# A change to a kernel

A Trainium2 kernel in raw Bass. Each change is traced through the code before it is run; then its result is given, and at the end why.

## The inputs

From the reference program:

~~~python
D_MODEL = 2048
BATCH = 1
SEQ = 256
DEPTH = 2
MEM_LEN = 256
N_MIXERS = 2
HEAD_DIM = 128
MIX_WIDTH = D_MODEL
CROSS_HEADS = 4
CROSS_WIDTH = CROSS_HEADS * HEAD_DIM
TOK_WIDTH = MIX_WIDTH - CROSS_WIDTH
CONV_WIDTH = 3
DIFF_HEAD_DIM = 64
DIFF_HEADS = TOK_WIDTH // (2 * DIFF_HEAD_DIM)
IN_WIDTH = 3 * TOK_WIDTH + CROSS_WIDTH + MIX_WIDTH
ROPE_THETA = 10000.0
RMS_EPS = 1e-6
Q_BLOCK = 128
NEG_BIG = -1e30
N_CONV_LAYERS = (DEPTH + 1) // 2
N_DIFF_LAYERS = DEPTH // 2
kernel_name = "hybrid_shortconv_diffattn_memxattn"
_drawn_inputs = setup_inputs
def setup_inputs(seed: int = 0) -> dict:
    key = jax.random.key(seed)
    ks = jax.random.split(key, 14)
    f32 = jnp.float32
    x = jax.random.normal(ks[0], (BATCH, SEQ, D_MODEL), f32)
    mem = jax.random.normal(ks[1], (BATCH, MEM_LEN, D_MODEL), f32)
    offsets = jax.random.randint(ks[2], (BATCH, 1), 0, 1024, dtype=jnp.int32)
    positions = offsets + jnp.arange(SEQ, dtype=jnp.int32)[None, :]
    pre_norm = 1.0 + 0.05 * jax.random.normal(ks[3], (DEPTH, D_MODEL), f32)
    post_norm = 1.0 + 0.05 * jax.random.normal(ks[4], (DEPTH, D_MODEL), f32)
    mem_norm = 1.0 + 0.05 * jax.random.normal(ks[5], (DEPTH, D_MODEL), f32)
    w_in = jax.random.normal(ks[6], (DEPTH, D_MODEL, IN_WIDTH), f32) * D_MODEL ** -0.5
    w_kv_mem = jax.random.normal(ks[7], (DEPTH, D_MODEL, 2 * CROSS_WIDTH), f32) * D_MODEL ** -0.5
    w_out = jax.random.normal(ks[8], (DEPTH, MIX_WIDTH, D_MODEL), f32) * MIX_WIDTH ** -0.5
    conv_w = jax.random.normal(ks[9], (N_CONV_LAYERS, TOK_WIDTH, CONV_WIDTH), f32) * CONV_WIDTH ** -0.5
    diff_lambda = 0.1 * jax.random.normal(ks[10], (N_DIFF_LAYERS, 4, DIFF_HEAD_DIM), f32)
    diff_subln = 1.0 + 0.05 * jax.random.normal(ks[11], (N_DIFF_LAYERS, 2 * DIFF_HEAD_DIM), f32)
    return {"x": x, "mem": mem, "positions": positions, "pre_norm": pre_norm,
            "post_norm": post_norm, "mem_norm": mem_norm, "w_in": w_in,
            "w_kv_mem": w_kv_mem, "w_out": w_out, "conv_w": conv_w,
            "diff_lambda": diff_lambda, "diff_subln": diff_subln}
def setup_inputs(seed=0):
    import zlib
    import numpy as np
    out = dict(_drawn_inputs(seed))
    spreads = {}
    factors = {'mem_norm': 8.0, 'diff_lambda': 4.473, 'diff_subln': 8.0}
    for name, (base, spread) in spreads.items():
        noise = np.random.default_rng([zlib.crc32(name.encode()), seed]).standard_normal(out[name].shape)
        drawn = base * np.exp(spread * noise) if base else spread * noise
        out[name] = __import__('jax').numpy.asarray(drawn.astype(out[name].dtype))
    for name, factor in factors.items():
        out[name] = (out[name] * factor).astype(out[name].dtype)
    return out
~~~

## The kernel

This version passes the check below. Parts that the changes do not touch are left out, as marked.

~~~python
import math
import numpy as np
import concourse.bass as bass
from concourse import mybir
D_MODEL, SEQ, MEM_LEN, DEPTH = 2048, 256, 256, 2
HEAD_DIM, CROSS_HEADS, DIFF_DIM, CONV_WIDTH = 128, 4, 64, 3
CROSS_WIDTH = CROSS_HEADS * HEAD_DIM
TOK_WIDTH = D_MODEL - CROSS_WIDTH
ROPE_THETA, RMS_EPS, NEG_BIG = 10000.0, 1e-6, -1e30
P = 128
KT = D_MODEL // P
TT = SEQ // P
BCOLS = 256
ACOLS = 512
UNIT = 1024
SLOTS = 4
B_UNITS = KT * BCOLS // UNIT
A_UNITS = KT * ACOLS // UNIT
B_KT = KT // B_UNITS
K_KT = UNIT // CROSS_WIDTH
A_KT = KT // A_UNITS
PAIRS = TOK_WIDTH // BCOLS
QM_COL = 3 * TOK_WIDTH
GATE_COL = QM_COL + CROSS_WIDTH
XGATE_COL = GATE_COL + TOK_WIDTH
OUT0_ORDER = [0, 2, 4, 6, 12, 14, 8, 10]
# ... lines 27 to 33 stand in the diff
PI_BELOW = 3.1415925
G_KM0, U_KM0 = 0, 0
G_VM0, U_VM0 = 2, 8
G_QM0, U_QM0 = 3, 16
G_XG0, U_XG0 = 5, 24
# ... lines 39 to 53 left out
    def __init__(self, eng, sem, base=0):
        self.eng, self.sem, self.base, self.n = eng, sem, base, 0
# ... lines 56 to 62 left out
def build(nc, x_in, mem_in, positions, pre_norm, post_norm, mem_norm, w_in, w_kv_mem, w_out,
# ... lines 64 to 73 left out
    XB = sb("memT_split", [P, KT, 2 * MEM_LEN], f32r)
    L1 = nc.alloc_sbuf_tensor_at("layer1_area", [P, KT * 2 * MEM_LEN], f32, offset=xb_at).ap()
    xres = sb("x_residual", [P, TT, D_MODEL])
    s_at = -(-nc.sbuf_base // 32) * 32
    S = sb("stage_area", [P, 2 * D_MODEL])
# ... lines 79 to 82 left out
    kmT = sb("kmT", [P, CROSS_HEADS, MEM_LEN])
    vm = sb("vm", [P, MEM_LEN // P, CROSS_WIDTH])
    qmT_at = -(-nc.sbuf_base // 32) * 32
    qmT = sb("qmT", [P, CROSS_HEADS, SEQ])
    area = sb("layer0_area", [P, D_MODEL + 4])
    small = sb("small_terms", [P, 2, 256])
    xgate = sb("cross_gate0", [P, CROSS_HEADS, SEQ])
    ident = sb("ident", [P, P])
# ... lines 91 to 93 left out
    mem_rstd_row = sb("mem_rstd_row", [P, MEM_LEN])
    gT = sb("normT", [P, 2 * DEPTH * KT])
    cols = sb("columns", [P, 104])
    mem_raw = S.rearrange("p (t d) -> p t d", t=TT)
    y_all = S.rearrange("p (t d) -> p t d", t=TT)
    V = S[:, 0:TT * TOK_WIDTH].rearrange("p (t d) -> p t d", t=TT)
    tanh1 = S[:, 3072:3584].rearrange("p (c t) -> p c t", c=2)
    br1 = S[:, 3584:4096].rearrange("p (c t) -> p c t", c=2)
# ... lines 102 to 109 stand in the diff
    vm_hi, vm_lo = ([f[:, 1024 * i:1024 * (i + 1)].rearrange("p (m e) -> p m e", m=MEM_LEN // P) for f in free]
                    for i in range(2))
    kmT_lo = sb_at("kmT_lo", [P, CROSS_HEADS, MEM_LEN], kmT_at)
    qmT_lo = sb_at("qmT_lo", [P, CROSS_HEADS, SEQ], qmT_at)
    crossT1 = L1[:, 7168:8192].rearrange("p (h t) -> p h t", h=CROSS_HEADS)
    def l1(at):
        return L1[:, at:at + 512]
    qT, qrot, kT, krot = l1(0), l1(512), l1(1024), l1(1536)
    sgate = [l1(2048).rearrange("p (c t) -> p c t", c=2), l1(2560).rearrange("p (c t) -> p c t", c=2)]
    prob = L1[:, 3072:4608].rearrange("p (h m k) -> p h m k", h=2, m=2)
    probT = L1[:, 4608:5376].rearrange("p (h k) -> p h k", h=2)
    prob_blocks = prob[:, :, 1, :]
    QUADRANTS = [(a, b) for a in range(4) for b in range(4)]
# ... lines 123 to 126 left out
    sq_junk = gpost.rearrange("p (t d) -> p t d", t=TT)
    xin = area[:, 0:512].rearrange("p (c t) -> p c t", c=2)
    val0 = area[:, 512:1024].rearrange("p (c t) -> p c t", c=2)
    def rows(a):
        return a.rearrange("p (t c) -> p t c", t=TT)
    def in_rows(a):
        return a.rearrange("p (c t) -> p t c", t=TT)
    xres_flat = xres.rearrange("p t d -> p (t d)")
    tap_slots = [xres_flat[:, 1536 * i:1536 * (i + 1)] for i in range(2)]
    x_rows, tanh_rows = rows(xres_flat[:, 3072:4096]), rows(area[:, 0:1024])
    u_rows, u_before, u_part, b_rows = (rows(S[:, 1024 * i:1024 * (i + 1)]) for i in range(4))
# ... lines 138 to 144 left out
    mem_rstd, x_rstd, y_rstd, both_rstd = cols[:, 4:6], cols[:, 6:8], cols[:, 8:10], cols[:, 4:8]
# ... lines 146 to 153 left out
    ps = nc.alloc_psum_tensor("psum", [P, 8, 512], f32).ap()
    def banks(s):
        return ps[:, 2 * s:2 * s + 2, :]
    score = ps[:, 4:8, :].rearrange("p (m b) c -> p m b c", b=2)
    score1 = score[:, :, 0, :].rearrange("p m (h k) -> p m h k", h=2)
    score0 = score[:, :, 1, 0:256].rearrange("p m (h k) -> p m h k", h=2)
    def sem(name):
        return nc.alloc_semaphore(name)
# ... lines 162 to 167 left out
    x_loaded, misc_loaded = [sem(f"x_loaded{i}") for i in range(TT)], sem("misc_loaded")
    x_again = sem("x_loaded_again")
    mem_rows_loaded, pre_rows_loaded = sem("mem_norm_loaded"), sem("pre_norm_loaded")
    unit_begun = [sem(f"unit{n}_first_half") for n in range(2)]
# ... lines 172 to 177 stand in the diff
    y_squared, y_taken = sem("y_squared"), sem("y_taken")
    ident_step, const_ready = sem("ident_step"), sem("const_ready")
    tr_done, tr_hi, tr_lo = sem("tr_done"), sem("tr_hi"), sem("tr_lo")
# ... lines 181 to 186 left out
    km_ready = sem("km_ready")
    xkeys_hi, xqueries_hi, xkeys_lo, xqueries_lo = (sem("xkeys_hi"), sem("xqueries_hi"), sem("xkeys_lo"),
                                                    sem("xqueries_lo"))
# ... lines 190 to 196 stand in the diff
    rope_done, s_done, max_ready, exp_done = sem("rope_done"), sem("score_done"), sem("max_ready"), sem("exp_done")
    w_ready, blocks_turned, wt_ready = sem("weights_ready"), sem("weight_blocks_turned"), sem("weightsT_ready")
# ... lines 199 to 206 left out
    def _(sp):
        def unit(u, slot, dst, src):
            if not isinstance(u, int) or u >= SLOTS:
                sp.wait_ge(lo_ready, u - SLOTS + 1)
            sp.dma_start(dst, src).then_inc(raw_loaded[slot], 16)
        def column_group(u, w, col, at={}):
            w = w.rearrange("(k p) n -> p k n", p=P)
            for n in range(B_UNITS):
                if n in at:
                    at[n]()
                unit(u + n, n % SLOTS, raw[:, n % SLOTS, :].rearrange("p (k c) -> p k c", k=B_KT),
                     w[:, B_KT * n:B_KT * (n + 1), bass.ds(col, BCOLS)])
        def row_group(u, w, col, order):
            w = w.rearrange("(k p) n -> p k n", p=P)
            for n, k in enumerate(order):
                unit(u + n, n % SLOTS, raw[:, n % SLOTS, :].rearrange("p (k c) -> p k c", k=A_KT),
                     w[:, k:k + A_KT, col:col + ACOLS])
# ... lines 224 to 226 left out
        def load_mem(i):
            part = slice(2 * P * i, 2 * P * (i + 1))
            sp.dma_start(mem_raw[:, :, part], mem_v[:, :, part]).then_inc(mem_loaded[i], 16)
        def load_x(t):
            sp.dma_start(xres[:, t, :], x_v[:, t, :]).then_inc(x_loaded[t], 16)
        def load_rest():
            sp.dma_start(cols[:, 0:2], rope_consts).then_inc(misc_loaded, 16)
            sp.dma_start(subg_raw, diff_subln[0].rearrange("(p a) -> p a", a=1)).then_inc(misc_loaded, 16)
        def first_keys(w):
            w = w.rearrange("(k p) n -> p k n", p=P)[:, :, 0:CROSS_WIDTH]
            for n in range(2):
                load_mem(n)
                sp.dma_start(raw[:, n, 0:CROSS_WIDTH], w[:, 2 * n, :]).then_inc(unit_begun[n], 16)
                sp.dma_start(raw[:, n, CROSS_WIDTH:], w[:, 2 * n + 1, :]).then_inc(raw_loaded[n], 16)
# ... lines 241 to 259 left out
        def shift_tokens(j):
            sp.wait_ge(bank_free, G_MIX + 4 * j + 2)
            for first, last in ((0, 112), (112, P - 1)):
                sp.dma_start(u_before[first + 1:last + 1, :, :], u_rows[first:last, :, :]).then_inc(u_shifted, 16)
# ... lines 264 to 268 left out
        for g in range(4):
            row_group(U_OUT0 + A_UNITS * g, w_out[0], ACOLS * g, OUT0_ORDER)
        memory(1, U_KM1)
        for i in range(2):
            column_group(U_QM1 + B_UNITS * i, w_in[1], QM_COL + BCOLS * i)
        for g in range(3):
            row_group(U_V + A_UNITS * g, w_in[1], 2 * TOK_WIDTH + ACOLS * g, in_order)
        def swap_halves(G, src, dst, loaded):
            sp.wait_ge(bank_free, G + 1)
            for b in range(4):
                o = 32 * (b ^ 1)
                sp.dma_start(dst[32 * b:32 * b + 32, :], src[o:o + 32, :]).then_inc(loaded, 16)
        def pair(p, first=False):
            for g, col in enumerate((0, TOK_WIDTH, GATE_COL)):
                column_group(p * (3 * B_UNITS) + (U_PAIR + B_UNITS * g), w_in[1], p * BCOLS + col)
                if g == 0 and not first:
                    swap_halves(p * 3 + (G_PAIR - 2), kT, krot, krot_loaded)
            swap_halves(p * 3 + G_PAIR, qT, qrot, qrot_loaded)
        pair(0, first=True)
        with sp.Fori(1, PAIRS) as p:
            pair(p)
        column_group(U_XG1, w_in[1], XGATE_COL)
        swap_halves(G_PAIR + 3 * PAIRS - 2, kT, krot, krot_loaded)
        column_group(U_XG1 + B_UNITS, w_in[1], XGATE_COL + BCOLS)
        for g in range(4):
            row_group(U_OUT1 + A_UNITS * g, w_out[1], ACOLS * g, OUT1_ORDER)
        out_v = out[0].rearrange("(p t) d -> p t d", p=P)
# ... lines 296 to 302 stand in the diff
        nc.gpsimd.memset(mask, 0.0).then_inc(ident_step, 1)
        nc.gpsimd.memset(ones, 1.0).then_inc(const_ready, 1)
        pool.wait_ge(ident_step, 2)
        nc.gpsimd.affine_select(out=ident, in_=ident, compare_op=ALU.not_equal, fill=1.0, base=0,
# ... lines 307 to 312 stand in the diff
        def first_bank_wait(G):
            if not isinstance(G, int) or G >= 2:
                pe.wait_ge(bank_free, G - 1)
        def column_group(G, u, s, X, x_steps=None, at={}):
            first_bank_wait(G)
            for n in range(B_UNITS):
                if n in at:
                    at[n]()
                if x_steps is not None:
                    pe.wait_ge(tr_lo, x_steps + 2 * (n + 1))
                pe.wait_ge(lo_ready, u + n + 1)
                hi = whi[:, n % SLOTS, :].rearrange("p (k c) -> p k c", k=B_KT)
                lo = wlo[:, n % SLOTS, :].rearrange("p (k c) -> p k c", k=B_KT)
                for k in range(B_KT):
                    kt = B_KT * n + k
                    for c in range(2):
                        o = banks(s)[:, c, :]
                        mm(o, hi[:, k, P * c:P * (c + 1)], X[:, kt, :], start=kt == 0, stop=False)
                        last = mm(o[:, SEQ:], lo[:, k, P * c:P * (c + 1)], X[:, kt, 0:SEQ],
                                  start=False, stop=kt == KT - 1)
                last.then_inc(unit_done, 1)
        def first_keys(X):
            def k_tile(n, k, tiles):
# ... lines 336 to 338 left out
                for c in tiles:
                    mm(ps[:, c, :], hi[:, P * c:P * (c + 1)], X[:, kt, :], start=kt == 0, stop=False)
# ... lines 341 to 363 left out
        def row_group(G, u, s, X, order, before=None, at={}, half_first=False):
# ... lines 365 to 368 left out
            for n, tiles in steps:
# ... lines 370 to 377 left out
                for k in range(A_KT):
                    for t in tiles:
# ... lines 380 to 383 left out
                        first, final = n == 0 and k == 0, n == len(order) - 1 and k == A_KT - 1
# ... lines 385 to 389 left out
                elif n == A_UNITS - 1:
                    last.then_inc(half_done, 1)
        def turn(n, src, ready=None):
# ... lines 393 to 398 left out
            for k in range(2):
                kt = 2 * (n % STEPS) + k
                for t in range(TT):
                    last = nc.tensor.transpose(ps[:, 4 + n % 4, 256 * k + P * t:256 * k + P * (t + 1)],
                                               src[:, t, P * kt:P * (kt + 1)], ident)
            last.then_inc(tr_done, 1)
        def cross_scores(l):
            pe.wait_ge(xkeys_lo, l + 1)
            pe.wait_ge(xqueries_lo, l + 1)
            for h in range(CROSS_HEADS):
                for t in range(TT):
                    o = ps[:, 4 + h, 256 * t:256 * (t + 1)]
                    q_hi, q_lo = (q[:, h, P * t:P * (t + 1)] for q in (qmT_hi[l], qmT_lo))
                    mm(o, q_lo, kmT_hi[l][:, h, :], start=True, stop=False)
# ... lines 413 to 426 stand in the diff
            for h in range(CROSS_HEADS):
# ... lines 428 to 434 stand in the diff
            last.then_inc(xo_done, 1)
        in_order = list(range(0, KT, A_KT))
        pe.wait_ge(const_ready, 3)
        def idle_turns(n):
            for _ in range(n):
                nc.tensor.transpose(ps[:, 6, 0:P], ident, ident)
        idle_turns(10)
        pe.wait_ge(mem_rows_loaded, 16)
        nc.tensor.transpose(ps[:, 7, 0:32], mem_rows, ident[0:32, 0:32]).then_inc(norm_turned, 1)
# ... lines 444 to 448 left out
        def turns_of(first, steps, src, ready=None):
            def run():
                if ready:
                    ready()
                for n in steps:
                    turn(first + n, src)
            return run
# ... lines 456 to 458 left out
        def rows_turn():
# ... lines 460 to 462 left out
            nc.tensor.transpose(ps[:, 7, 256:288], pre_rows, ident[0:32, 0:32]).then_inc(norm_turned, 1)
            for t in range(TT):
                last = mm(ps[:, 7, P * t:P * (t + 1)], ones, diag[:, P * t:P * (t + 1)], start=True, stop=True)
# ... lines 466 to 470 left out
        row_group(G_VM0, U_VM0, 0, XB, in_order,
                  at={6: rows_turn, 7: turns_of(N_X, range(4), xres, x_ready)})
        column_group(G_QM0, U_QM0, 1, XA, x_steps=N_X, at={1: turns_of(N_X, range(4, 8), xres)})
        column_group(G_QM0 + 1, U_QM0 + B_UNITS, 0, XA)
        column_group(G_XG0, U_XG0, 1, XA)
# ... lines 476 to 482 stand in the diff
        def branch_turn(j):
            pe.wait_ge(b_ready, j + 1)
            pe.wait_ge(branch_ready, j + 1)
            for c in range(4):
                for t in range(TT):
                    last = nc.tensor.transpose(ps[:, 4 + c // 2, 256 * (c % 2) + P * t:256 * (c % 2) + P * (t + 1)],
                                               b_rows[:, t, P * c:P * (c + 1)], ident)
# ... lines 490 to 512 left out
        column_group(G_KM1 + 1, U_KM1 + B_UNITS, (G_KM1 + 1) % 2, XB)
        row_group(G_VM1, U_VM1, G_VM1 % 2, XB, in_order,
                  at={1: turns_of(N_H1, range(4), y_all, lambda: pe.wait_ge(xs_ready, 4)),
                      4: turns_of(N_H1, range(4, 8), y_all)})
        column_group(G_QM1, U_QM1, G_QM1 % 2, XA, x_steps=N_H1)
        column_group(G_QM1 + 1, U_QM1 + B_UNITS, (G_QM1 + 1) % 2, XA)
        for g in range(3):
            row_group(G_V + g, U_V + A_UNITS * g, (G_V + g) % 2, XA, in_order)
# ... lines 521 to 529 stand in the diff
            for h in range(2):
                o = ps[:, 6, 256 * h:256 * (h + 1)]
                v = [V[:, t, bass.ds(p * (2 * P) + P * h, P)] for t in range(TT)]
                mm(o[:, 0:P], probT[:, h, 0:P], v[0], start=True, stop=True)
                mm(o[:, P:], probT[:, h, P:2 * P], v[0], start=True, stop=False)
                last = mm(o[:, P:], probT[:, h, 2 * P:], v[1], start=False, stop=True)
            last.then_inc(pv_done, 1)
        def diff_out_turn(p, exps=None):
            pe.wait_ge(on_ready, p + 1)
            if exps is not None:
                pe.wait_ge(exp_done, exps)
            for g in range(4):
                last = nc.tensor.transpose(ps[:, 7, P * g:P * (g + 1)], o_sb[:, g, :], ident)
            last.then_inc(n_done, 1)
        def diff_scores(p, first=False):
            pe.wait_ge(rope_done, p * 2 + 2)
            if not first:
                pe.wait_ge(o_taken, p)
            for h in range(2):
                for t in range(TT):
# ... lines 550 to 554 left out
        def pair(p, s, first=False, second=False):
            G, u = p * 3 + G_PAIR, p * (3 * B_UNITS) + U_PAIR
            in_query, in_keys, in_gate = {}, {}, {}
            if not first:
                in_query[1] = lambda: diff_scores(p - 1, second)
                in_gate[1] = lambda: diff_values(p - 1)
            if not first and not second:
                in_keys[3] = lambda: diff_out_turn(p - 2, p * 8)
            column_group(G, u, s, XA, at=in_query)
            column_group(G + 1, u + B_UNITS, 1 - s, XA, at=in_keys)
            column_group(G + 2, u + 2 * B_UNITS, s, XA, at=in_gate)
        pair(0, G_PAIR % 2, first=True)
        pe.wait_ge(xo_taken, 1)
        pair(1, (G_PAIR + 1) % 2, second=True)
        with pe.Fori(2, PAIRS, 2) as p:
            pair(p, G_PAIR % 2)
            pair(p + 1, (G_PAIR + 1) % 2)
        column_group(G_XG1, U_XG1, G_XG1 % 2, XA,
# ... lines 573 to 586 stand in the diff
        run = nc.scalar.activation
        act.dma_start(mem_rows, mem_norm.rearrange("l (k p) -> (l k) p", p=P)).then_inc(mem_rows_loaded, 16)
        act.dma_start(pre_rows, pre_norm.rearrange("l (k p) -> (l k) p", p=P)).then_inc(pre_rows_loaded, 16)
        act.wait_ge(const_ready, 1)
        run(cols[:, 94:95], ones[:, 0:1], ACT.Copy)
        def high(u, n, n0=0):
            for i in range(n0, n):
# ... lines 594 to 597 left out
                run(whi[:, slot, :], raw[:, slot, :], ACT.Copy).then_inc(hi_ready, 1)
        def take_small(G, u, s):
            act.wait_ge(unit_done, u + B_UNITS)
            if not isinstance(G, int) or G >= 1:
                act.wait_ge(bank_free, G)
            run(small, banks(s)[:, :, SEQ:], ACT.Copy).then_inc(small_copied, 1)
# ... lines 604 to 608 left out
        def column_group(G, u, s, at={}):
            ahead(u, B_UNITS, at)
            take_small(G, u, s)
        def row_group(G, u, s, outs, scale=None, at={}):
# ... lines 613 to 615 left out
            if scale is None:
                run(outs, banks(s), ACT.Copy).then_inc(bank_free, 1)
            else:
                run(outs[:, 0, :], banks(s)[:, 0, :], ACT.Copy, scale=scale[:, 0:1])
                run(outs[:, 1, :], banks(s)[:, 1, :], ACT.Copy, scale=scale[:, 1:2]).then_inc(bank_free, 1)
        def out_group(i, u, s, at={}):
# ... lines 622 to 639 left out
        def begin_roots():
            act.wait_ge(const_ready, 3)
            run(root_begun, ident[:, 0:1], ACT.Sqrt)
        def squares(src, junk, dst, done):
            run(junk, src, ACT.Square, accum_out=dst).then_inc(done, 1)
        def turned(n, X, g0):
            act.wait_ge(tr_done, n + 1)
            for k in range(2):
                kt = 2 * (n % STEPS) + k
                dst, src = X[:, kt, 0:256], ps[:, 4 + n % 4, 256 * k:256 * (k + 1)]
                if n >= N_H1:
                    dst, src = in_rows(dst), src.rearrange("p (t c) -> p t c", t=TT)
                last = run(dst, src, ACT.Copy, scale=gT[:, g0 + kt:g0 + kt + 1])
            last.then_inc(tr_hi, 1)
        def keep(n):
            act.wait_ge(tr_lo, n + 1)
            run(memT[:, 2 * n:2 * n + 2, :], ps[:, 4 + n % 4, :].rearrange("p (k t) -> p k t", k=2), ACT.Copy)\
                .then_inc(kept_even, 1)
        def scaled_again(steps):
            for n in steps:
                act.wait_ge(kept_odd if n % 2 else kept_even, n // 2 + 1)
                for kt in (2 * n, 2 * n + 1):
                    last = run(XB[:, kt, 0:256], memT[:, kt, :], ACT.Copy, scale=gT[:, 3 * KT + kt:3 * KT + kt + 1])
                last.then_inc(mem1_hi, 1)
        def cross_exp(l):
            act.wait_ge(xmax_ready, l + 1)
# ... lines 666 to 675 stand in the diff
        def cross_queries_high(l):
            act.wait_ge(bank_free, (G_QM0, G_QM1)[l] + 2)
            run(qmT_hi[l], qmT, ACT.Copy).then_inc(xqueries_hi, 1)
        def cross_vm_high(l):
            act.wait_ge(xs_done, l + 1)
            act.wait_ge(bank_free, (G_VM0, G_VM1)[l] + 1)
            run(vm_hi[l], vm, ACT.Copy).then_inc(vm_hi_ready, 1)
        def steps_of(first, steps, X, g0):
            return lambda: [turned(first + n, X, g0) for n in steps]
        def half_squares(src, half, t, column, done):
            part = slice(half * (D_MODEL // 2), (half + 1) * (D_MODEL // 2))
            at = 4 * half + column
            run(sq_junk[:, t, :], src[:, t, part], ACT.Square, accum_out=half_ss[:, at:at + 1]).then_inc(done, 1)
# ... lines 689 to 695 left out
        def first_high(n, half):
            act.wait_ge(raw_loaded[n] if half else unit_begun[n], 16)
            part = slice(CROSS_WIDTH * half, CROSS_WIDTH * (half + 1))
            run(whi[:, n, part], raw[:, n, part], ACT.Copy).then_inc(hi_ready if half else hi_begun, 1)
# ... lines 700 to 718 left out
        def take_keys(i):
# ... lines 720 to 722 left out
            run(small, banks(i)[:, :, SEQ:], ACT.Copy).then_inc(small_copied, 1)
# ... lines 724 to 733 left out
        row_group(G_VM0, U_VM0, 0, vm, scale=mem_rstd, at={6: steps_of(N_X, range(4), XA, 0)})
        column_group(G_QM0, U_QM0, 1, at={0: steps_of(N_X, range(4, 8), XA, 0)})
        act.wait_ge(tr_lo, N_X + STEPS)
        def load_taps(j):
            taps = conv_w[0:1, ACOLS * j:ACOLS * (j + 1), :].rearrange("l c k -> l (c k)")
# ... lines 739 to 742 left out
        column_group(G_QM0 + 1, U_QM0 + B_UNITS, 0, at={2: lambda: cross_keys_high(0)})
        scaled_again(range(4, 8))
        def tanh_of(G, src, dst):
            act.wait_ge(bank_free, G + 1)
            run(dst, src, ACT.Tanh, scale=0.5).then_inc(tanh_done, 1)
        column_group(G_XG0, U_XG0, 1, at={0: lambda: cross_queries_high(0)})
        tanh_of(G_XG0, val0, xin)
        cross_exp(0)
        column_group(G_XG0 + 1, U_XG0 + B_UNITS, 0, at={2: lambda: cross_vm_high(0)})
        tanh_of(G_XG0 + 1, val0, xin)
        cross_take(0)
        def branch_high(j):
            act.wait_ge(b_turned, j + 1)
            run(XC[:, 4 * j:4 * j + 4, 0:SEQ], ps[:, 4:6, :].rearrange("p b (h t) -> p (b h) t", h=2), ACT.Copy)\
# ... lines 757 to 760 left out
        for j in range(MIXES):
            for g in range(4):
# ... lines 763 to 767 left out
                if g == 3:
                    act.wait_ge(unit_done, u + A_UNITS)
                    act.wait_ge(bank_free, G)
                    run(tanh_rows, banks(G % 2), ACT.Tanh, scale=0.5).then_inc(tanh_done, 1)
        act.wait_ge(bank_free, G_OUT0)
        act.dma_start(gpost, post_norm[0:1, :].partition_broadcast(P)[:, 0, :]).then_inc(gpost_loaded, 16)
        def load_x_again(n):
            def run():
                t, part = n // 2, slice(n % 2 * (D_MODEL // 2), (n % 2 + 1) * (D_MODEL // 2))
                act.dma_start(xres[:, t, part], x_in[0].rearrange("(p t) d -> p t d", p=P)[:, t, part])\
                   .then_inc(x_again, 16)
            return run
# ... lines 780 to 785 left out
        for t in range(TT):
            act.wait_ge(x_new, t + 1)
            squares(xres[:, t, :], y_all[:, t, :], ss[:, 2 + t:3 + t], x_squared)
        act.dma_start(gpost, post_norm[1:2, :].partition_broadcast(P)[:, 0, :]).then_inc(gpost_loaded, 16)
        column_group(G_KM1 + 1, U_KM1 + B_UNITS, (G_KM1 + 1) % 2)
        row_group(G_VM1, U_VM1, G_VM1 % 2, vm, scale=mem_rstd,
# ... lines 792 to 797 left out
        column_group(G_QM1 + 1, U_QM1 + B_UNITS, (G_QM1 + 1) % 2, at={1: lambda: cross_keys_high(1)})
        def tables():
            act.wait_ge(angle_ready, 1)
            run(cosT, cosT, ACT.Sin)
            run(sinT, sinT, ACT.Sin)
            run(lam_exp, lam_dot, ACT.Exp).then_inc(table_ready, 1)
        for g in range(3):
            row_group(G_V + g, U_V + A_UNITS * g, (G_V + g) % 2, V[:, :, ACOLS * g:ACOLS * (g + 1)],
                      at=({2: lambda: cross_queries_high(1)}, {3: lambda: cross_vm_high(1)}, {2: tables})[g])
            if g == 0:
                cross_exp(1)
            elif g == 1:
                cross_take(1)
        def move_weights(p, first, last):
            act.wait_ge(blocks_turned, p + 1)
            for a, b in QUADRANTS[first:last]:
                to = probT.rearrange("p h (k a r) -> p h k a r", k=3, a=4)[32 * b:32 * b + 32, :, :, a, :]
                block = prob_blocks.rearrange("p h (k b r) -> p h k b r", k=3, b=4)[32 * a:32 * a + 32, :, :, b, :]
                run(to, block, ACT.Copy).then_inc(wt_ready, 1)
        def take_values(p):
            act.wait_ge(pv_done, p + 1)
            o = ps[:, 6, :].rearrange("p (g e) -> p g e", g=4)
            run(o_sb, o, ACT.Copy).then_inc(o_copied, 1)
            for g in range(4):
                run(o_sq[:, g, :], o[:, g, :], ACT.Square, accum_out=ss[:, 4 + g:5 + g]).then_inc(o_copied, 1)
        def exps(p):
            act.wait_ge(max_ready, p + 1)
            for m in range(2):
                for h in range(2):
                    for t in range(TT):
                        i = 4 * m + 2 * h + t
                        run(prob[:, h, m, P * t:P * (1 + 2 * t)], (score0 if t == 0 else score1)[:, m, h, :],
                            ACT.Exp, bias=xnegmax[:, i:i + 1], scale=D_SCALE,
                            accum_out=xsum[:, i:i + 1]).then_inc(exp_done, 1)
        def pair(p, s, first=False):
            G, u = p * 3 + G_PAIR, p * (3 * B_UNITS) + U_PAIR
            column_group(G, u, s, at={} if first else {2: lambda: exps(p - 1)})
            column_group(G + 1, u + B_UNITS, 1 - s,
                         at={} if first else {1: lambda: move_weights(p - 1, 0, 8), 2: lambda: move_weights(p - 1, 8, 16)})
            column_group(G + 2, u + 2 * B_UNITS, s, at={} if first else {1: lambda: take_values(p - 1)})
            tanh_of(G + 2, val1, tanh1)
        pair(0, G_PAIR % 2, first=True)
        with act.Fori(1, PAIRS - 1, 2) as p:
            pair(p, (G_PAIR + 1) % 2)
            pair(p + 1, G_PAIR % 2)
        pair(PAIRS - 1, (G_PAIR + 1) % 2)
        column_group(G_XG1, U_XG1, G_XG1 % 2, at={2: lambda: exps(PAIRS - 1)})
        tanh_of(G_XG1, val1, tanh1)
        column_group(G_XG1 + 1, U_XG1 + B_UNITS, (G_XG1 + 1) % 2,
                     at={1: lambda: move_weights(PAIRS - 1, 0, 8), 2: lambda: move_weights(PAIRS - 1, 8, 16)})
        tanh_of(G_XG1 + 1, val1, tanh1)
# ... lines 849 to 854 stand in the diff
        MULT, ADD, SUB, MAX, MIN = ALU.mult, ALU.add, ALU.subtract, ALU.max, ALU.min
        def low(u, n, n0=0):
# ... lines 857 to 861 left out
        def combine(G, columns, u, s, dst):
            dve.wait_ge(lo_ready, u + (SLOTS + B_UNITS))
            dve.wait_ge(small_copied, columns + 1)
            V_.tensor_tensor(dst, banks(s)[:, :, 0:SEQ], small, ADD).then_inc(bank_free, 1)
        def ahead(u, n, at, first=0):
            for i in range(first, n):
# ... lines 868 to 870 left out
        def column_group(G, columns, u, s, dst, at={}):
            ahead(u, B_UNITS, at)
            combine(G, columns, u, s, dst)
        def row_group(u, at={}, first=0):
            ahead(u, min(A_UNITS, UNITS - (u + SLOTS)), at, first)
        def turned(n, X, g0):
            dve.wait_ge(tr_hi, n + 1)
            for k in range(2):
                kt = 2 * (n % STEPS) + k
                hi_x, lo_x, src = X[:, kt, 0:256], X[:, kt, 256:512], ps[:, 4 + n % 4, 256 * k:256 * (k + 1)]
# ... lines 881 to 892 left out
        def rsqrt(st, dst, total, count, eps=None, between=None):
# ... lines 894 to 913 left out
        def split_branch(st, src, k, in_order=False):
# ... lines 915 to 922 left out
        st = Steps(dve, dve_step)
        dve.wait_ge(norm_turned, 1)
        V_.tensor_copy(gT[:, 2 * KT:4 * KT], ps[:, 7, 0:32]).then_inc(norm_ready, 1)
# ... lines 926 to 928 left out
        def op(ins):
            st.did(ins)
            st.need()
# ... lines 932 to 937 left out
        def first_low(n, half):
            dve.wait_ge(hi_ready if half else hi_begun, n + 1)
            part = slice(CROSS_WIDTH * half, CROSS_WIDTH * (half + 1))
# ... lines 941 to 971 left out
        def combine_keys(i, lows):
            dve.wait_ge(lo_ready, lows)
            dve.wait_ge(small_copied, i + 1)
            V_.tensor_tensor(kmT[:, 2 * i:2 * i + 2, :], banks(i)[:, :, 0:SEQ], small, ADD).then_inc(bank_free, 1)
# ... lines 976 to 985 left out
        def take_row():
            dve.wait_ge(norm_turned, 2)
            dve.wait_ge(row_done, 1)
            V_.tensor_copy(gT[:, 0:2 * KT], ps[:, 7, 256:288]).then_inc(norm_ready, 1)
            V_.tensor_copy(mem_rstd_row, ps[:, 7, 0:256]).then_inc(row_copied, 1)
        def scale_x(dst):
            for t in range(TT):
                V_.tensor_scalar(dst[:, t, :], xres[:, t, :], x_rstd[:, t:t + 1], None, MULT).then_inc(xs_ready, 1)
        def scale_h1():
            dve.wait_ge(x_squared, 4 + TT)
            rsqrt(st, x_rstd, ss[:, 2:4], D_MODEL)
            st.need()
            scale_x(y_all)
        def first_tokens():
            row_diagonals()
            scale_x(xres)
        row_group(U_VM0, first=2, at={2: first_tokens, 4: take_row, 6: steps_of(N_X, range(4), XA, 0)})
# ... lines 1003 to 1006 left out
        def low_part(lo, whole, hi, ready, l, done):
            dve.wait_ge(ready, l + 1)
            V_.tensor_tensor(lo, whole, hi.bitcast(f32), SUB).then_inc(done, 1)
        def cross_keys_low(l):
            low_part(kmT_lo, kmT, kmT_hi[l], xkeys_hi, l, xkeys_lo)
        def cross_queries_low(l):
            low_part(qmT_lo, qmT, qmT_hi[l], xqueries_hi, l, xqueries_lo)
# ... lines 1014 to 1021 stand in the diff
        op(V_.tensor_scalar(subg, subg_raw, 0.5 * (1.0 - LAMBDA_INIT), None, MULT))
        def silu_twice(tanhs, tanh, gate, dst):
            dve.wait_ge(tanh_done, tanhs)
            return V_.scalar_tensor_tensor(dst, tanh, 1.0, gate, ADD, MULT)
        def cross_max(l):
            dve.wait_ge(xs_done, l + 1)
            op(V_.tensor_reduce(xmax, ps[:, 4:8, :].rearrange("p h (t k) -> p (h t) k", t=2), AX, MAX))
            V_.tensor_scalar(xnegmax, xmax, -X_SCALE, None, MULT).then_inc(xmax_ready, 1)
        def cross_normalise(l):
            dve.wait_ge(xexp_done, 8 * (l + 1))
            op(V_.reciprocal(xrcp, xsum))
            for g in range(8):
                last = V_.tensor_scalar(xprob[l][:, g, :], xprob[l][:, g, :], xrcp[:, g:g + 1], None, MULT)
# ... lines 1035 to 1040 stand in the diff
        cross_normalise(0)
        column_group(G_XG0 + 1, 5, U_XG0 + B_UNITS, 0, val0, at={3: lambda: cross_vm_low(0)})
        op(silu_twice(2, xin, val0, xgate[:, 2:4, :]))
        cross_weights_low(0)
        cross_o = ps[:, 4:6, :].rearrange("p b (h t) -> p (b h) t", h=2)
        def first_cross_branch():
            dve.wait_ge(xo_done, 1)
            op(V_.scalar_tensor_tensor(xg_flat, ps[:, 4:6, :].rearrange("p b c -> p (b c)"), 0.5, xg_flat, MULT, MULT))
# ... lines 1049 to 1056 left out
        def taps(j, k):
            return tap(j, k).unsqueeze(1).broadcast_to([P, TT, ACOLS])
# ... lines 1059 to 1073 left out
        for j in range(MIXES):
# ... lines 1075 to 1089 left out
            V_.scalar_tensor_tensor(b_rows, tanh_rows, 1.0, banks((G + 3) % 2), ADD, MULT).then_inc(bank_free, 1)
            dve.wait_ge(bank_free, G + 4)
            V_.scalar_tensor_tensor(b_rows, b_rows, 0.5, u_rows, MULT, MULT).then_inc(b_ready, 1)
        def out_group(i, u, s, at={}):
# ... lines 1094 to 1097 left out
            part = slice(ACOLS * g, ACOLS * (g + 1))
            V_.tensor_tensor(y_all[:, 1, part], banks(s)[:, 1, :], gpost[:, part], MULT).then_inc(y_taken, 1)
            dve.wait_ge(y_squared, 2 * i + 1)
            V_.tensor_tensor(y_all[:, 0, part], banks(s)[:, 0, :], gpost[:, part], MULT).then_inc(bank_free, 1)
# ... lines 1102 to 1120 left out
        row_group(U_VM1, at={1: steps_of(N_H1, range(4), XA, KT), 4: steps_of(N_H1, range(4, 8), XA, KT)})
# ... lines 1122 to 1124 left out
        row_group(U_V, at={3: lambda: cross_queries_low(1)})
# ... lines 1126 to 1151 left out
        dve.wait_ge(xo_done, 2)
        V_.tensor_copy(crossT1, cross_o).then_inc(xo_taken, 1)
# ... lines 1154 to 1159 left out
        def rope(st, loaded, loads, t, rot):
# ... lines 1161 to 1164 left out
            V_.tensor_tensor(t, t, rot, ADD).then_inc(rope_done, 1)
# ... lines 1166 to 1171 left out
        def out_take(st, p, parity):
            dve.wait_ge(n_done, p + 1)
            V_.scalar_tensor_tensor(br1, two(ps[:, 7, :]), subg, sgate[parity], MULT, MULT).then_inc(o_taken, 1)
            dve.wait_ge(o_taken, p + 2)
            split_branch(st, br1, bass.ds(p * 2, 2), in_order=True)
        def softmax_max(st, p):
            dve.wait_ge(s_done, p + 1)
            for sc in (score0, score1[:, :, :, P:]):
                st.did(V_.tensor_tensor(sc, sc, mask4, ADD))
            st.need()
            mx = xmax.rearrange("p (m h t) -> p m h t", m=2, h=2)
            st.did(V_.tensor_reduce(mx[:, :, :, 0], score0, AX, MAX))
            st.did(V_.tensor_reduce(mx[:, :, :, 1], score1, AX, MAX))
            st.need()
            V_.tensor_scalar(xnegmax, xmax, -D_SCALE, None, MULT).then_inc(max_ready, 1)
        def softmax_weights(st, p, parity):
            dve.wait_ge(exp_done, p * 8 + 8)
            sum0, rcp1 = xsum[:, 0:4], xrcp[:, 4:8]
            st.did(V_.reciprocal(rcp1, xsum[:, 4:8]))
            st.did(V_.scalar_tensor_tensor(o_eps[parity], sum0, RMS_EPS, sum0, MULT, MULT))
            st.need()
            st.did(V_.scalar_tensor_tensor(rcp1, rcp1, neg_lam, sum0, MULT, MULT))
            st.need()
            for h in range(2):
                for t in range(TT):
                    seg = slice(P * t, P * (1 + 2 * t))
                    last = V_.scalar_tensor_tensor(prob[:, h, 0, seg], prob[:, h, 1, seg],
                                                   rcp1[:, 2 * h + t:2 * h + t + 1], prob[:, h, 0, seg],
                                                   MULT, ADD)
            last.then_inc(w_ready, 1)
            dve.wait_ge(w_ready, p + 1)
            V_.transpose(prob_blocks, prob[:, :, 0, :]).then_inc(blocks_turned, 1)
        def pair(st, p, s, parity, first=False, second=False):
# ... lines 1205 to 1210 left out
            if not first:
                in_query[1] = lambda: softmax_max(st, p - 1)
                in_query[2] = lambda: softmax_weights(st, p - 1, 1 - parity)
            if not first and not second:
                in_query[3] = lambda: out_norm(st, p - 2, parity)
                in_gate[1] = lambda: out_take(st, p - 2, parity)
            column_group(G, c, u, s, two(qT), at=in_query)
            column_group(G + 1, c + 1, u + B_UNITS, 1 - s, two(kT))
            column_group(G + 2, c + 2, u + 2 * B_UNITS, s, val1, at=in_gate)
            dve.wait_ge(bank_free, G + 3)
            st.did(silu_twice(p + (MIXES + 3), tanh1, val1, sgate[parity]))
        pair(st, 0, G_PAIR % 2, 0, first=True)
        pair(st, 1, (G_PAIR + 1) % 2, 1, second=True)
        before_pairs, TWO_PAIR_STEPS = st.base + st.n, 2 * (4 + 12 + 1 + 8)
        with dve.Fori(2, PAIRS, 2) as p:
# ... lines 1226 to 1229 left out
        st = Steps(dve, dve_step, before_pairs + (PAIRS - 2) * (TWO_PAIR_STEPS // 2))
        def cross_branch(i, tanhs):
            G = G_XG1 + i
            dve.wait_ge(bank_free, G + 1)
            op(silu_twice(tanhs, tanh1, val1, val1))
            op(V_.scalar_tensor_tensor(val1, val1, 0.5, crossT1[:, 2 * i:2 * i + 2, :], MULT, MULT))
# ... lines 1236 to 1242 stand in the diff
        cross_branch(1, MIXES + PAIRS + 4)
# ... lines 1244 to 1250 stand in the diff
            op(V_.tensor_reduce(y_half, y_ss.rearrange("p (t g) -> p t g", t=TT)[:, :, 0:3], AX, ADD))
            V_.tensor_scalar(y_part, y_half, 1.0 / D_MODEL, RMS_EPS, MULT, ADD).then_inc(part_ready, 1)
        row_group(U_OUT1 + 3 * A_UNITS, at={2: y_known})
        part, last_banks = slice(3 * ACOLS, 4 * ACOLS), banks((G_OUT1 + 3) % 2)
        def y_minus_half(t):
            dve.wait_ge(y_squared, 15 + t)
            op(V_.tensor_scalar(rs_v[:, t:t + 1], y_ss[:, 4 * t + 3:4 * t + 4], 1.0 / D_MODEL, y_part[:, t:t + 1],
                                MULT, ADD))
            st.did(V_.tensor_scalar(y_half[:, t:t + 1], rs_v[:, t:t + 1], -0.5, None, MULT))
        def y_rstd_of(t):
            y, half, about = y_rstd[:, t:t + 1], y_half[:, t:t + 1], rs_t[:, t:t + 1]
# ... lines 1262 to 1268 stand in the diff
                                    xres[:, t, cols_], MULT, ADD).then_inc(out_ready, 1)
        dve.wait_ge(bank_free, G_OUT1 + 3)
        dve.wait_ge(part_ready, 1)
        for t in range(TT):
# ... lines 1273 to 1275 left out
            op(V_.tensor_tensor(y_all[:, t, part], last_banks[:, t, :], gpost[:, part], MULT))
            y_rstd_of(t)
            for store in STORES:
# ... lines 1279 to 1303 left out
~~~

## The check

Each version is built for the chip and then run in the instruction-level simulator with its race detector on. The run must end, and the outputs must be finite and agree with the reference within bounds. A version can fail by a data race, a semaphore race, a deadlock, NaN or inf, wrong values, a read of memory that it has not written, or a refusal by the build. The simulator fills memory that was never written with NaN and refuses most reads of bytes that still belong to an earlier tile. The race detector takes semaphore waits and drains, with what follows from them, as order. Queue order serves between TensorE's matmuls and transposes, except in the row-tile case below; on another engine it does not order a compute instruction's write after an earlier compute instruction's read, whatever the distance. It also counts as data races, when nothing orders them, two engines on one PSUM bank and 32-partition quadrant, reads included; two matmuls from different row tiles of one tiling mode into one bank and quadrant; and two Pool instructions in which different Q7 cores both read or both write the same 16 partitions, the cores being counted from each operand's start partition. A wait on an engine's compute instruction covers its earlier compute instructions. Most reads of SBUF or PSUM bytes last written under another tensor's name are refused, padding included.

## Change 1, to the kernel above

~~~diff
--- before.py
+++ after.py
@@ -27,7 +27,7 @@
 OUT1_ORDER = [0, 2, 4, 6, 12, 14, 8, 10]
 MIXES = TOK_WIDTH // ACOLS
 MIX_COLS = (0, 2 * TOK_WIDTH, TOK_WIDTH, QM_COL + CROSS_WIDTH)
-STORES = [(0, 0, 1024), (0, 1024, 2048)] + [(1, ACOLS * g, ACOLS * (g + 1)) for g in range(4)]
+STORES = [(0, 0, 1024), (0, 1024, 2048)] + [(1, ACOLS * g, ACOLS * (g + 1)) for g in range(1, 4)]
 LAMBDA_INIT = 0.8 - 0.6 * math.exp(-0.3 * 1)
 TWO_PI = (6.28125, 2029 / 2 ** 20, 2 * math.pi - 6.28125 - 2029 / 2 ** 20)
 ROUND = 1.5 * 2.0 ** 23
@@ -102,8 +102,10 @@
     xprob = [a[:, 0:2048].rearrange("p (h k) -> p h k", h=2 * CROSS_HEADS) for a in (S, L1)]
     def sb_at(name, shape, at, dt=f32r):
         return nc.alloc_sbuf_tensor_at(name, shape, dt, offset=at).ap()
-    xprobT_hi, xprobT_lo = ([sb_at(f"xprobT_{part}{l}", [P, CROSS_HEADS, 2 * MEM_LEN], at + first)
+    xprobT_hi, xprobT_lo = ([sb_at(f"xprobT_{part}{l}", [P, 4, 512], at + first)
                              for l, at in enumerate((s_at, xb_at))] for part, first in (("hi", 4 * 2048), ("lo", 0)))
+    xprobT = [a[:, 0:2048].rearrange("p (a c) -> p a c", a=4) for a in (S, L1)]
+    xblocks = [a[:, 2048:4096] for a in (S, L1)]
     free = [XC[:, 12:16, :].rearrange("p k c -> p (k c)"), sb_at("cross_hi1", [P, 2048], xb_at + 4 * 4096)]
     kmT_hi, qmT_hi = ([f[:, 1024 * i:1024 * (i + 1)].rearrange("p (h t) -> p h t", h=CROSS_HEADS) for f in free]
                       for i in range(2))
@@ -172,6 +174,7 @@
     hi_begun, lo_begun = sem("first_hi_halves"), sem("first_lo_halves")
     keys_half, tile_turned = sem("first_keys_half_done"), sem("first_tiles_turned")
     gpost_loaded, out_stored = sem("gpost_loaded"), sem("out_stored")
+    rstd_known, first_scaled, first_added = sem("last_rstd_known"), sem("first_columns_scaled"), sem("first_columns_added")
     qrot_loaded, krot_loaded = sem("qrot_loaded"), sem("krot_loaded")
     late_loaded = sem("positions_lambda_loaded")
     mem_squared, x_squared, x_new = sem("mem_squared"), sem("x_squared"), sem("x_new")
@@ -190,7 +193,8 @@
     vm_hi_ready, vm_lo_ready, xpt_hi = sem("vm_hi_ready"), sem("vm_lo_ready"), sem("xprobT_hi_ready")
     xs_done, xmax_ready, xexp_done, xprob_ready = (sem("xscore_done"), sem("xmax_ready"),
                                                    sem("xexp_done"), sem("xprob_ready"))
-    xt_done, xpt_ready, xo_done, xo_taken = sem("xturn_done"), sem("xprobT_ready"), sem("xout_done"), sem("xout_taken")
+    xblocks_turned, xblocks_moved = sem("xprob_blocks_turned"), sem("xprob_blocks_moved")
+    xpt_ready, xo_done, xo_taken = sem("xprobT_ready"), sem("xout_done"), sem("xout_taken")
     tanh_done, branch_ready = sem("tanh_done"), sem("branch_ready")
     u_shifted, taps_loaded = sem("u_shifted"), [sem(f"conv_taps_loaded{j}") for j in range(MIXES)]
     b_ready, b_turned, b_hi = sem("branch_rows_ready"), sem("branch_rows_turned"), sem("branch_hi")
@@ -296,7 +300,7 @@
         for n, (t, lo_col, hi_col) in enumerate(STORES):
             sp.wait_ge(out_ready, n + 1)
             sp.dma_start(out_v[:, t, lo_col:hi_col], xres[:, t, lo_col:hi_col]).then_inc(out_stored, 16)
-        sp.wait_ge(out_stored, 16 * len(STORES))
+        sp.wait_ge(out_stored, 16 * (len(STORES) + 1))
     @block.gpsimd
     def _(pool):
         nc.gpsimd.memset(ident, 0.0).then_inc(ident_step, 1)
@@ -307,6 +311,9 @@
                                 pattern=[[-1, P]], channel_multiplier=1).then_inc(const_ready, 1)
         nc.gpsimd.affine_select(out=mask, in_=mask, compare_op=ALU.is_ge, fill=NEG_BIG, base=0,
                                 pattern=[[-1, P]], channel_multiplier=1).then_inc(const_ready, 1)
+        pool.wait_ge(first_scaled, 1)
+        nc.gpsimd.tensor_tensor(xres[:, 1, 0:ACOLS], y_all[:, 1, 0:ACOLS], xres[:, 1, 0:ACOLS], ALU.add)\
+          .then_inc(first_added, 1)
     @block.tensor
     def _(pe):
         mm = nc.tensor.matmul
@@ -413,14 +420,6 @@
                     mm(o, q_hi, kmT_lo[:, h, :], start=False, stop=False)
                     last = mm(o, q_hi, kmT_hi[l][:, h, :], start=False, stop=True)
             last.then_inc(xs_done, 1)
-        def cross_turn(l):
-            pe.wait_ge(xprob_ready, l + 1)
-            for h in range(CROSS_HEADS):
-                for m in range(MEM_LEN // P):
-                    for t in range(TT):
-                        last = nc.tensor.transpose(ps[:, 4 + h, 256 * m + P * t:256 * m + P * (t + 1)],
-                                                   xprob[l][:, 2 * h + t, P * m:P * (m + 1)], ident)
-                last.then_inc(xt_done, 1)
         def cross_values(l):
             pe.wait_ge(vm_lo_ready, l + 1)
             pe.wait_ge(xpt_ready, 4 * (l + 1))
@@ -428,7 +427,8 @@
                 o = ps[:, 4 + h // 2, 256 * (h % 2):256 * (h % 2) + 256]
                 for m in range(MEM_LEN // P):
                     v_hi, v_lo = (v[l][:, m, P * h:P * (h + 1)] for v in (vm_hi, vm_lo))
-                    p_hi, p_lo = (p[l][:, h, 256 * m:256 * (m + 1)] for p in (xprobT_hi, xprobT_lo))
+                    p_hi, p_lo = (p[l].rearrange("p a (h t m r) -> p h m t a r", h=CROSS_HEADS, t=TT, m=2)[:, h, m]
+                                  for p in (xprobT_hi, xprobT_lo))
                     mm(o, v_lo, p_hi, start=m == 0, stop=False)
                     mm(o, v_hi, p_lo, start=False, stop=False)
                     last = mm(o, v_hi, p_hi, start=False, stop=m == 1)
@@ -476,7 +476,6 @@
         pe.wait_ge(bank_free, G_QM0 + 2)
         cross_scores(0)
         column_group(G_XG0 + 1, U_XG0 + B_UNITS, 0, XA)
-        cross_turn(0)
         def first_cross_values():
             pe.wait_ge(bank_free, G_VM0 + 1)
             cross_values(0)
@@ -521,9 +520,7 @@
             if g == 0:
                 pe.wait_ge(bank_free, G_QM1 + 2)
                 cross_scores(1)
-            elif g == 1:
-                cross_turn(1)
-            else:
+            elif g == 2:
                 cross_values(1)
         def diff_values(p):
             pe.wait_ge(wt_ready, p * 16 + 16)
@@ -573,14 +570,16 @@
                      at={1: lambda: diff_scores(PAIRS - 1)})
         column_group(G_XG1 + 1, U_XG1 + B_UNITS, (G_XG1 + 1) % 2, XA)
         done0 = MIXES + 1
+        def last_values():
+            diff_values(PAIRS - 1)
+            diff_out_turn(PAIRS - 2, PAIRS * 8)
         for g in range(4):
             if g >= 2:
                 y_wait(4 + g - 2)
             row_group(G_OUT1 + g, U_OUT1 + A_UNITS * g, (G_OUT1 + g) % 2, XC, OUT1_ORDER,
                       before=branch_wait({0: done0 + PAIRS - 2, 4: done0 + PAIRS - 1, 5: done0 + PAIRS,
                                           6: done0 + PAIRS + 1, 7: done0 + PAIRS + 2}),
-                      at={0: lambda: diff_out_turn(PAIRS - 2, PAIRS * 8), 1: lambda: diff_values(PAIRS - 1),
-                          5: lambda: diff_out_turn(PAIRS - 1)} if g == 0 else {},
+                      at={2: last_values, 6: lambda: diff_out_turn(PAIRS - 1)} if g == 0 else {},
                       half_first=g == 3)
     @block.scalar
     def _(act):
@@ -666,10 +665,15 @@
             for g in range(2 * CROSS_HEADS):
                 run(xprob[l][:, g, :], ps[:, 4 + g // 2, 256 * (g % 2):256 * (g % 2) + 256], ACT.Exp,
                     bias=xnegmax[:, g:g + 1], scale=X_SCALE, accum_out=xsum[:, g:g + 1]).then_inc(xexp_done, 1)
+        def cross_move(l):
+            act.wait_ge(xblocks_turned, 4 * (l + 1))
+            for a, b in QUADRANTS:
+                act.dma_start(xprobT[l][32 * b:32 * b + 32, a, :], xblocks[l][32 * a:32 * a + 32, 512 * b:512 * (b + 1)])\
+                   .then_inc(xblocks_moved, 16)
         def cross_take(l):
-            for h in range(CROSS_HEADS):
-                act.wait_ge(xt_done, 4 * l + h + 1)
-                run(xprobT_hi[l][:, h, :], ps[:, 4 + h, :], ACT.Copy).then_inc(xpt_hi, 1)
+            act.wait_ge(xblocks_moved, 256 * (l + 1))
+            for a in range(4):
+                run(xprobT_hi[l][:, a, :], xprobT[l][:, a, :], ACT.Copy).then_inc(xpt_hi, 1)
         def cross_keys_high(l):
             act.wait_ge(km_ready, l + 1)
             run(kmT_hi[l], kmT, ACT.Copy).then_inc(xkeys_hi, 1)
@@ -849,6 +853,11 @@
         for g in range(4):
             out_group(4 + g, U_OUT1 + A_UNITS * g, (G_OUT1 + g) % 2,
                       at={1: begin_roots} if g == 1 else {1: lambda: take_values(PAIRS - 1)} if g == 0 else {})
+        act.wait_ge(rstd_known, 2)
+        run(y_all[:, 1, 0:ACOLS], y_all[:, 1, 0:ACOLS], ACT.Copy, scale=y_rstd[:, 1:2]).then_inc(first_scaled, 1)
+        act.wait_ge(first_added, 1)
+        act.dma_start(out[0].rearrange("(p t) d -> p t d", p=P)[:, 1, 0:ACOLS], xres[:, 1, 0:ACOLS])\
+           .then_inc(out_stored, 16)
     @block.vector
     def _(dve):
         V_ = nc.vector
@@ -1014,8 +1023,8 @@
         def cross_vm_low(l):
             low_part(vm_lo[l], vm, vm_hi[l], vm_hi_ready, l, vm_lo_ready)
         def cross_weights_low(l):
-            for h in range(CROSS_HEADS):
-                low_part(xprobT_lo[l][:, h, :], ps[:, 4 + h, :], xprobT_hi[l][:, h, :], xpt_hi, 4 * l + h, xpt_ready)
+            for a in range(4):
+                low_part(xprobT_lo[l][:, a, :], xprobT[l][:, a, :], xprobT_hi[l][:, a, :], xpt_hi, 4 * l + a, xpt_ready)
         column_group(G_QM0 + 1, 3, U_QM0 + B_UNITS, 0, qmT[:, 2:4, :], at={3: lambda: cross_keys_low(0)})
         scaled_again(range(4, 8))
         dve.wait_ge(misc_loaded, 16 * 2)
@@ -1035,6 +1044,11 @@
                 if g < 7:
                     st.did(last)
             last.then_inc(xprob_ready, 1)
+            dve.wait_ge(xprob_ready, l + 1)
+            for h in range(CROSS_HEADS):
+                blocks = xblocks[l].rearrange("p (b h c r) -> p h c b r", b=4, h=CROSS_HEADS, c=4)[:, h]
+                V_.transpose(blocks, xprob[l][:, 2 * h:2 * h + 2, :].rearrange("p t (m b r) -> p (t m) b r", m=2, b=4))\
+                  .then_inc(xblocks_turned, 1)
         column_group(G_XG0, 4, U_XG0, 1, val0, at={0: lambda: cross_queries_low(0)})
         op(silu_twice(1, xin, val0, xgate[:, 0:2, :]))
         cross_max(0)
@@ -1236,7 +1250,7 @@
             split_branch(st, val1, slice(12 + 2 * i, 14 + 2 * i), in_order=True)
         columns = columns_before(G_XG1, 21)
         column_group(G_XG1, columns, U_XG1, G_XG1 % 2, val1,
-                     at={1: lambda: softmax_max(st, PAIRS - 1), 2: lambda: softmax_weights(st, PAIRS - 1, 1)})
+                     at={0: lambda: softmax_max(st, PAIRS - 1), 2: lambda: softmax_weights(st, PAIRS - 1, 1)})
         cross_branch(0, MIXES + PAIRS + 3)
         column_group(G_XG1 + 1, columns + 1, U_XG1 + B_UNITS, (G_XG1 + 1) % 2, val1,
                      at={2: lambda: out_norm(st, PAIRS - 2, 0)})
@@ -1244,7 +1258,7 @@
         for g in range(3):
             out_group(4 + g, U_OUT1 + A_UNITS * g, (G_OUT1 + g) % 2,
                       at={1: lambda: out_take(st, PAIRS - 2, 0), 2: lambda: out_norm(st, PAIRS - 1, 1),
-                          5: lambda: out_take(st, PAIRS - 1, 1)}
+                          4: lambda: out_take(st, PAIRS - 1, 1)}
                       if g == 0 else {})
         def y_known():
             dve.wait_ge(y_squared, 14)
@@ -1262,7 +1276,8 @@
             dve.wait_ge(root_ready, t + 1)
             op(V_.reciprocal(y, y_root[:, t:t + 1]))
             op(V_.scalar_tensor_tensor(about, y, y, half, MULT, MULT))
-            op(V_.scalar_tensor_tensor(y, about, 1.5, y, ADD, MULT))
+            V_.scalar_tensor_tensor(y, about, 1.5, y, ADD, MULT).then_inc(rstd_known, 1)
+            dve.wait_ge(rstd_known, t + 1)
         def finish(t, lo_col, hi_col):
             cols_ = slice(lo_col, hi_col)
             V_.scalar_tensor_tensor(xres[:, t, cols_], y_all[:, t, cols_], y_rstd[:, t:t + 1],
~~~

### Trace

1. The hunks, in order.
 - STORES: row 1 loses columns 0:512, leaving 2 + 3 = 5 entries.
 - xprobT_hi/lo written as [P, 4, 512], same shape and same bytes. New views are xprobT = area[0:2048] and xblocks = area[2048:4096], over S and L1.
 - New semaphores: rstd_known, first_scaled, first_added, xblocks_turned, xblocks_moved. xt_done is gone.
 - SP's final wait becomes 16 * (5 + 1).
 - Pool gains one tensor_tensor add on xres[:, 1, 0:512].
 - PE: cross_turn and both its calls are removed; the cross_values operand view changes; diff_values and the diff_out_turns move inside the first out group of layer 1.
 - ACT: def cross_move (16 DMAs); cross_take now waits on xblocks_moved and reads xprobT; a tail with scale, wait and store.
 - DVE: cross_weights_low reads xprobT; cross_normalise gains four transposes; softmax_max goes from 1 to 0; out_take goes from 5 to 4; rstd_known is incremented and waited on.

2. Does the block transpose give the right layout? The input view is xprob[32a+i, 2h+t, 128m+32b+r]. The output view "(b h c r)" puts it at xblocks[32a+r, 512b+128h+32c+i], with c = 2t+m. The move copies xblocks[32a:32a+32, 512b:512b+512] to xprobT[32b:32b+32, a, :]. Partition 32b+r then holds key 128m+32b+r, and the free index is (a, h, t, m, i). The PE view "p a (h t m r) -> p h m t a r" taken at [h, m] yields column 128t+32a+i, the query. Sizes: 4*2*2*32 = 512. The layout is right, provided the moves run.

3. Bytes and names. xprobT_hi starts 4*2048 = 8192 bytes in, which is element 2048, so it lies on xblocks. xprobT_lo lies on xprobT. The hi copy comes after the wait for the moves that read xblocks. The lo subtraction reads S and writes the same elements under the lo name, one a at a time, so later a's are still S's. xprobT itself would last be written by the DMA under S's (or L1's) name. That closes on names, again provided the DMAs are issued.

4. Order of the transposes: `dve.wait_ge(xprob_ready, l + 1)` comes after the last normalising write and covers the earlier ones. Each h writes its own blocks. In layer 0, S's upper half held mem_raw; its readers come before tr_hi and mem_squared, which feed DVE work done earlier. In layer 1, L1[2048:4096] is XB tiles 4 to 7; PE's last reads of them precede cross_scores(1), and cross_max waits on xs_done. Both closed.

5. Who increments xblocks_moved? The only `.then_inc(xblocks_moved, 16)` sits inside `def cross_move(l)`. Who calls cross_move? On ACT, the layer 0 sequence reads:
 - `cross_exp(0)`
 - `column_group(G_XG0 + 1, ..., at={2: lambda: cross_vm_high(0)})`
 - `tanh_of(G_XG0 + 1, val0, xin)`
 - `cross_take(0)`
 No cross_move stands among them. In layer 1 the at tuple is `{2: cross_queries_high(1)}, {3: cross_vm_high(1)}, {2: tables}`, then `cross_exp(1)` after g == 0 and `cross_take(1)` after g == 1. None there either.

6. Could a line left out hold the call? Those lines are unchanged from the passing version, and the name cross_move is first defined by this diff, as an added def. An unchanged line calling it would have been an undefined name before. No added line in any hunk calls it: the ACT hunks are only the one with the definitions and the tail. So the function is never run and its 16 DMAs are never emitted.

7. Follow cross_take(0): `act.wait_ge(xblocks_moved, 256 * (l + 1))` waits for 256 while the semaphore stays at 0. ACT stops there. Then xpt_hi never rises, DVE stops in cross_weights_low(0) at its first low_part (xpt_hi >= 1), xpt_ready stays 0, and PE stops in cross_values(0) at xpt_ready >= 4. SP stops once its raw slots run dry, since lo_ready no longer rises. This does not depend on timing. With the call present the count would be 16*16 = 256, so the constant is meant for exactly the missing DMAs.

8. Is anything met before that wait? Work before it in layer 0 is unchanged except the removed cross_turn and the added transposes. cross_turn held the wait on xprob_ready and wrote banks 4 to 7. With it gone, PE's next write to banks 4 and 5 is cross_values, held by xpt_ready and vm_lo_ready. ACT's exps read those banks before xexp_done, and DVE's transposes come after that. No race appears earlier. The transpose is of fp32 SBUF tiles in 32-blocks, with a strided block pattern; the Trainium skill gives 32x32 blocks as the DVE's form. The matmul's moving operand has three free dims (2, 4, 32), 256 elements, into a 256-column output inside one bank; the pattern stays inside the partition.

9. The remaining places, briefly.
 - softmax_max at 0 waits for s_done from PE's step 1, which needs lo_ready u+2; the four-slot lead already supplies it.
 - out_take(PAIRS-1) at 4 needs PE's step 6; before it DVE has made lows up to u+8, enough for unit 6 (u+7). Branch counts for steps 4 and 5 are the cross branches, done earlier.
 - last_values at 2 needs 96 wt_ready, issued in the XG1+1 group. ACT's take_values at 1 waits for last_values at PE step 2, which needs only u+2.
 - Tail: rstd_known reaches 2, ACT scales, Pool adds two SBUF operands, ACT stores; out_stored totals 5*16 + 16 = 96, matching SP's wait. This chain is sound but never reached.

10. Weighing: the one certain fault is the wait for 256 on a semaphore that no emitted instruction increments. It is met in layer 0 on every schedule, before any output. A refusal of the new operand shapes is a small remaining possibility. The forecast is a hang with ACT at cross_take(0), DVE at xpt_hi and PE at xpt_ready.

Verdict before the run: it deadlocks (chance of passing: 3 in 100).

### Result

The version deadlocked.

~~~text
DeadlockException: Deadlock detected!
simulate(): machine quiescent with 56 timeline(s) still parked — deadlock:
  core 0 I-1499: parked on SemWait { wait: SyncWait { sync_type: semaphore, id: 174, ant_name: Some("xprobT_ready"), wait_mode: sem_ge_imm, wait_value: Some(4), wait_reg: None }, receive_overhead_ns: 29 }
  core 0 I-1516: parked on Dev
~~~

## Trying a fix

Steps 5 to 7 found it: `xprobT_ready` at 4, where I-1499 parks, follows from `cross_move` never being called; the message is cut at I-1516. A repair issues both layers' moves. Step 9 missed a hidden slip: `last_values` publishes `pv_done` before turning `o_sb`.

~~~diff
--- before.py
+++ after.py
@@ -572,6 +572,6 @@
         done0 = MIXES + 1
         def last_values():
+            diff_out_turn(PAIRS - 2, PAIRS * 8)
             diff_values(PAIRS - 1)
-            diff_out_turn(PAIRS - 2, PAIRS * 8)
         for g in range(4):
             if g >= 2:
@@ -755,4 +755,5 @@
         column_group(G_XG0 + 1, U_XG0 + B_UNITS, 0, at={2: lambda: cross_vm_high(0)})
         tanh_of(G_XG0 + 1, val0, xin)
+        cross_move(0)
         cross_take(0)
         def branch_high(j):
@@ -812,4 +813,5 @@
                 cross_exp(1)
             elif g == 1:
+                cross_move(1)
                 cross_take(1)
         def move_weights(p, first, last):
~~~

Sixteen moves of 16 give 256 per layer. The old `cross_take` already depended on `xprob_ready` at the same places, so waiting there for the transposes adds no cycle. The swap makes `pv_done` follow the PE reads of `o_sb`, before `take_values` overwrites it. The remaining risk is in paths the deadlock hid: the 32x32 block layout, the reuse of the two areas under other names, and the tail across ACT and Pool. Chance of passing: 83 in 100.

The patched version passed the check.

The run confirms that with both moves issued and the `last_values` pair swapped the deadlock is gone and no check fails behind it; the patched version was not run on a chip. The patch cures the fault. That the wait in layer 1 adds no cycle rests on left-out lines, which hold DVE's call of `cross_normalise(1)`; the run bears it out. No run took the two moves without the `last_values` swap, so the need for the swap is read from the code.

## Why change 1 failed

A wait needs increments that are actually issued; the rule is in the code, since a `def` emits no instruction until it is called. Before the change, `cross_take` waited on `xt_done`, and PE called `cross_turn(0)` and `cross_turn(1)`, which raised it. A chip would hang too (not run); the Trainium skill's page on debugging hangs lists unsatisfiable semaphore waits as a cause.

The trace in hindsight. The trace's forecast was right, and steps 5 to 7 decided it.

Step 9 is false in "which needs lo_ready u+2": PE's `column_group` runs `at[1]()` before that step's wait, so only u+1 is needed. Its unit counts for the out group rest on left-out lines.

Step 9 also missed a second fault. With `diff_values(PAIRS - 1)` first, `pv_done` frees ACT's `run(o_sb, o, ACT.Copy)` while PE's later `diff_out_turn(PAIRS - 2, ...)` still reads `o_sb`: likely a race (not run). The patched version restores the old order, so `pv_done` covers the turn.

Step 4's claim about `mem_raw` readers rests on left-out lines.

To carry over. When a change adds a helper that holds the only increments of a semaphore, find for each wait on that semaphore enough calls that do not themselves depend on the wait. When two steps of an engine are merged or reordered, check which buffer the first one's increment releases while the second still reads it.
